# A change to a kernel

A Trainium2 kernel in raw Bass. Each change is traced through the code before it is run; then its result is given, and at the end why.

## The inputs

From the reference program:

~~~python
D_MODEL = 1024
BATCH = 1
SEQ = 1024
DEPTH = 2
N_MEM = 256
HEAD_DIM = 64
N_DIL_HEADS = 12
DIL_WIDTH = N_DIL_HEADS * HEAD_DIM
DIL_PATTERNS = ((128, 1), (512, 4), (2048, 16))
BLOCK = 128
N_SGU_GROUPS = 12
SGU_GROUP_DIM = 64
SGU_WIDTH = N_SGU_GROUPS * SGU_GROUP_DIM
CHUNK = 128
N_MEM_HEADS = 4
MEM_WIDTH = N_MEM_HEADS * HEAD_DIM
MIX_WIDTH = DIL_WIDTH + MEM_WIDTH
D_FF = ((-(-8 * D_MODEL // 3) + 255) // 256) * 256
DN_ALPHA = (2 * DEPTH) ** 0.25
DN_BETA = (8 * DEPTH) ** -0.25
N_A = (DEPTH + 1) // 2
N_B = DEPTH // 2
IN_A = 3 * DIL_WIDTH + MEM_WIDTH
IN_B = 2 * SGU_WIDTH + MEM_WIDTH
LN_EPS = 1e-5
kernel_name = "hybrid_dilated_gmlp_memory_deepnorm"
_drawn_inputs = setup_inputs
def setup_inputs(seed: int = 0) -> dict:
    key = jax.random.key(seed)
    ks = jax.random.split(key, 18)
    f32 = jnp.float32
    D = D_MODEL
    def nrm(k, shape, scale):
        return jax.random.normal(k, shape, f32) * scale
    return {
        "x": nrm(ks[0], (BATCH, SEQ, D), 1.0),
        "mem": nrm(ks[1], (BATCH, N_MEM, D), 1.0),
        "a_w_in": nrm(ks[2], (N_A, D, IN_A), D ** -0.5),
        "b_w_in": nrm(ks[3], (N_B, D, IN_B), D ** -0.5),
        "sgu_ln_g": 1.0 + nrm(ks[4], (N_B, SGU_WIDTH), 0.02),
        "sgu_ln_b": nrm(ks[5], (N_B, SGU_WIDTH), 0.02),
        "sgu_w_s": nrm(ks[6], (N_B, N_SGU_GROUPS, CHUNK, CHUNK), CHUNK ** -0.5),
        "sgu_b_s": 1.0 + nrm(ks[7], (N_B, N_SGU_GROUPS, CHUNK), 0.02),
        "w_mem_kv": nrm(ks[8], (DEPTH, D, 2 * MEM_WIDTH), D ** -0.5),
        "w_out": nrm(ks[9], (DEPTH, MIX_WIDTH, D), DN_BETA * MIX_WIDTH ** -0.5),
        "ln_mix_g": 1.0 + nrm(ks[10], (DEPTH, D), 0.02),
        "ln_mix_b": nrm(ks[11], (DEPTH, D), 0.02),
        "w_gate": nrm(ks[12], (DEPTH, D, D_FF), D ** -0.5),
        "w_up": nrm(ks[13], (DEPTH, D, D_FF), D ** -0.5),
        "w_down": nrm(ks[14], (DEPTH, D_FF, D), DN_BETA * D_FF ** -0.5),
        "ln_ffn_g": 1.0 + nrm(ks[15], (DEPTH, D), 0.02),
        "ln_ffn_b": nrm(ks[16], (DEPTH, D), 0.02),
    }
def setup_inputs(seed=0):
    import zlib
    import numpy as np
    out = dict(_drawn_inputs(seed))
    spreads = {}
    factors = {}
    for name, (base, spread) in spreads.items():
        noise = np.random.default_rng([zlib.crc32(name.encode()), seed]).standard_normal(out[name].shape)
        drawn = base * np.exp(spread * noise) if base else spread * noise
        out[name] = __import__('jax').numpy.asarray(drawn.astype(out[name].dtype))
    for name, factor in factors.items():
        out[name] = (out[name] * factor).astype(out[name].dtype)
    return out
~~~

## The kernel

This version passes the check below. Parts that the changes do not touch are left out, as marked.

~~~python
import numpy as np
import concourse.bass as bass
import concourse.mybir as mybir
F32 = mybir.dt.float32
F32R = mybir.dt.float32r
ALU = mybir.AluOpType
ACT = mybir.ActivationFunctionType
P = 128
S = 1024
D = 1024
M = 256
HD = 64
NT = S // P
KT = D // P
DIL_W = 768
# ... lines 16 to 19 left out
NG = DIL_W // HD
NF = FF // P
NS = NF - 4
NCONV = 2
# ... lines 24 to 27 left out
UNITS_BEFORE_LAST = EARLY + DOWNS * NP
UNITS_OF_FFN = UNITS_BEFORE_LAST + 16
# ... lines 30 to 32 left out
UNIT = 1024
WS = 6
RS = 2
# ... lines 36 to 44 left out
A_XTH, A_XTL, A_XR = 0, 32 * KB, 64 * KB
A_WH, A_WL, A_RAW = 96 * KB, 120 * KB, 144 * KB
A_MV, A_MO, A_X = 152 * KB, 176 * KB, 184 * KB
# ... lines 48 to 57 left out
    return bias.astype(np.float32), np.eye(P, dtype=np.float32)
def build(nc, a, out):
    base = -(-nc.sbuf_base // 64) * 64
    def at(name, shape, dt, off):
        return nc.alloc_sbuf_tensor_at(name, shape, dt, offset=base + off)
    sems = {}
    def sem(name):
        if name not in sems:
            sems[name] = nc.alloc_semaphore(name)
        return sems[name]
    XTh = at("XTh", [P, KT, S], F32R, A_XTH)
    XTl = at("XTl", [P, KT, S], F32R, A_XTL)
    XR = at("XR", [P, NT, D], F32, A_XR)
    Wh = at("Wh", [P, WS, UNIT], F32R, A_WH)
    Wl = at("Wl", [P, WS, UNIT], F32R, A_WL)
    raw = at("raw", [P, RS, UNIT], F32, A_RAW)
# ... lines 74 to 88 left out
    MO = at("MO", [P, NMP, S], F32, A_MO)
# ... lines 90 to 95 stand in the diff
        Vs = at("aVs", [P, 12, 2, P], F32R, A_XR + 16 * KB)
        Ks = [[at(f"aK{hd}{i}", [P, 512], F32R, off) for i, off in enumerate(
            (w + 20 * KB + 512, A_XR + (28 + 2 * hd) * KB, A_MV + (20 + 2 * hd) * KB))]
# ... lines 99 to 123 left out
    WSh = at("WSh", [P, NG, P], F32R, A_X)
    WSl = at("WSl", [P, NG, P], F32R, A_X + 6 * KB)
    wsraw = at("wsraw", [P, NG, P], F32, A_X + 12 * KB)
# ... lines 127 to 174 left out
    ident = small("ident", [P, P])
# ... lines 176 to 184 left out
    zcol = small("zcol", [P, 1])
    rden = small("rden", [P, 4])
    tick = small("tick", [P, 16])
    warm = small("warm", [P, 1])
    ps = nc.alloc_psum_tensor("ps", [P, 8 * 512], F32)
    def bank(b, n=512, off=0):
        return ps[:, 512 * b + off:512 * b + off + n]
    def cols(w, c0):
        return w[:, bass.ds(c0, P)].rearrange("(k p) c -> p k c", p=P)
    def load(sp, u, src, width=P):
        if not (isinstance(u, int) and u < RS):
            sp.wait_ge(split_done, u - RS + 1)
        slot = load.turn % RS
        load.turn += 1
        dst = raw[:, slot, :]
        if len(src.shape) == 3:
            dst = dst.rearrange("p (k c) -> p k c", c=width)
        sp.dma_start(dst, src).then_inc(raw_landed[slot], 16)
    load.turn = 0
    split_done = sem("split_done")
    raw_landed = [sem(f"raw_landed{i}") for i in range(RS)]
# ... lines 206 to 210 left out
    def letters(p):
        return "qkv" if p >= NMP else "kqv"
# ... lines 213 to 218 left out
        for L in range(2):
# ... lines 220 to 242 left out
        for L in range(2):
# ... lines 244 to 248 left out
    def split(pool, u, before=None, dst=None):
        slot, turn = slot_of(u), u % RS
        high, low = (Wh[:, slot, :], Wl[:, slot, :]) if dst is None else dst
# ... lines 252 to 282 left out
        low = VEl[0][:, :, cs] if k < 4 else VEl[k // 2 - 1][:, :, k % 2 * P:k % 2 * P + P]
# ... lines 284 to 310 left out
        return M if kind == "mem" else P * (tile_of(n)[0] + 1)
    def items(kind):
        found = []
        for s in range(8):
            nk = 2 if kind == "mem" else 2 * (s // 2) + 2
# ... lines 316 to 328 left out
    ITEMS = [sum(len(items(kind_of(x))) for x in range(g)) for g in range(len(PAIRS) + 1)]
# ... lines 330 to 355 left out
    def at_(name, value=None):
        s = sem(f"att_{name}")
        return s if value is None else (s, value)
# ... lines 359 to 389 left out
        if (what, g, h) in BANK1:
# ... lines 391 to 393 left out
        if (what, g, h) in BANK1:
# ... lines 395 to 403 left out
    def spread(what, g, h, first, parts, begun=0):
# ... lines 405 to 454 left out
    def leads(L):
# ... lines 456 to 459 left out
        for q, (g, x) in enumerate(steps):
            its = [j for j, (g2, i) in enumerate(seq) if g2 == g and items(kind_of(g))[i][0] == x]
            while done < len(steps) and done - q <= (1 if steps[done] == (8, 4) else LEAD[kind_of(steps[done][0])]):
# ... lines 463 to 469 left out
                else:
# ... lines 471 to 476 stand in the diff
        if k0 == 0:
# ... lines 478 to 488 stand in the diff
            else:
                xh, xl = XTh[:, k, h * 512:h * 512 + 512], XTl[:, k, h * 512:h * 512 + 512]
            mm = three(bank(proj_bank(g, what, h), n), wh, wl, xh, xl, k == 0, k == KT - 1)
        if k1 == KT:
            mm.then_inc(at_(f"{what}_proj"), 1)
# ... lines 494 to 500 left out
        for what, g, h, k0, k1 in steps:
# ... lines 502 to 525 left out
        for what, g, h, k0, k1 in steps:
# ... lines 527 to 552 left out
    def turn_probs_pe(pe, g, i):
        kind, it = kind_of(g), items(kind_of(g))[i]
        s, lo, first, last = it
        gi = ITEMS[g] + i
# ... lines 557 to 566 left out
    def pv_pe(pe, g, i):
        kind, it, bf = kind_of(g), items(kind_of(g))[i], buf(g)
        s, lo, first, last = it
        gi = ITEMS[g] + i
# ... lines 571 to 579 left out
        if (g, c) == (8, 1) and first and hd == 0:
            pe.wait_ge(*at_("k_low", 2 * (KV[9] + 1)))
        dst = bank(6 + C % 2, 2 * P, 256 * hd)
        b = pt_block(gi)
        for k in range(2):
            V = bf.Vs[:, v_slot(g, lo + k), hd, :]
            ends = last and k == 1
            cols = slice(0, b + 3, b + 2) if ends and kind == "dil" else slice(b + 2 * k, b + 2 * k + 2)
# ... lines 588 to 590 left out
    def recip_pe(pe, g, c):
# ... lines 592 to 594 left out
        for q in range(2):
            mm = nc.tensor.transpose(bank(6 + C % 2, P, q * P), RB[:, q, :, :].rearrange("p a d -> p (a d)"), ident[:, :])
        mm.then_inc(at_("rden_turned"), 1)
    def attention_pe(pe, L, ready=lambda g, i: None):
        seq = stream(L)
        begin, soon, early, late = leads(L)
        for g, n in begin:
            scores_pe(pe, g, n)
# ... lines 603 to 609 stand in the diff
                ready(g, i)
                one, two = split_steps(plan(g, i))
                if L == 0:
                    for i4, k in BEFORE_SCORES.get(j - len(seq), ()):
                        first_piece_pe(pe, 0, i4, k)
                for t in early[j]:
                    scores_pe(pe, *t)
                turn_probs_pe(pe, g, i)
                for t in soon[j]:
                    scores_pe(pe, *t)
            if L == 0:
                for i4, k in BESIDE.get(j - len(seq), ()):
                    first_piece_pe(pe, 0, i4, k)
            if closing(L, j - RECIP_AT):
                recip_pe(pe, *closing(L, j - RECIP_AT))
            if L == 0 and j == len(seq) + RECIP_AT - 1:
                first_piece_pe(pe, 0, 1, 3)
                first_piece_pe(pe, 1, 0, 0)
                first_piece_pe(pe, 1, 1, 0)
            if L == 1 and j - len(seq) in TAIL_FILLS and j > len(seq):
                vfill_pe(pe, TAIL_FILLS[j - len(seq)], 0, KT)
            if j < len(seq):
                fill_pe(pe, one)
                for t in late[j]:
                    scores_pe(pe, *t)
            if 1 <= j <= len(seq):
                pv_pe(pe, *seq[j - 1])
            if j < len(seq):
                fill_pe(pe, two)
            if L == 1 and j == len(seq):
                vfill_pe(pe, TAIL_FILLS[0], 0, KT)
            if L == 0 and j == len(seq):
                for i4, k in ((0, 2), (1, 2), (0, 3)):
                    first_piece_pe(pe, 0, i4, k)
    def q_again(g, h):
        return at_(f"q_again{h}", 2 + 32 * g)
    def q_act(act, g, h):
# ... lines 647 to 650 left out
        for hd in range(2):
            nc.scalar.activation(bf.Qh[own(hd), hd, cs], b[own(hd), :], ACT.Copy, scale=QSCALE).then_inc(at_("q_high"), 1)
        for hd in range(2):
            act.wait_ge(*at_("q_high", 2 * rank(g, "q", h) + hd + 1))
            if g in (0, 8):
                nc.scalar.activation(bf.Qh[other(hd), hd, cs], bf.Qh[own(hd), hd, cs].bitcast(F32),
                                     ACT.Copy).then_inc(at_(f"q_again{h}"), 16 if g else 1)
            else:
                act.dma_start(bf.Qh[other(hd), hd, cs].bitcast(F32), bf.Qh[own(hd), hd, cs].bitcast(F32)).then_inc(at_(f"q_again{h}"), 16)
    def k_act(act, g, h):
# ... lines 661 to 663 left out
        for hd in range(2):
            nc.scalar.activation(buf(g).K(g, hd, h)[own(hd), 0:n], b[own(hd), :], ACT.Copy).then_inc(at_("k_high"), 1)
    def v_act(act, g, h):
        n = proj_cols(g, "v")
        act.wait_ge(*at_("v_proj", rank(g, "v", h) + 1))
        nc.scalar.activation(buf(g).vT[:, 0:n], bank(proj_bank(g, "v", h), n), ACT.Copy).then_inc(at_("v_copied"), 1)
    def v_high_act(act, g, h):
        m = proj_cols(g, "v") // P
# ... lines 672 to 677 stand in the diff
        return step[0] == "take"
    def evacuate_act(act, steps):
        for what, g, h, k0, k1 in steps:
            if what == "turn":
# ... lines 682 to 694 left out
    def pt_high_act(act, g, i):
        gi = ITEMS[g] + i
        act.wait_ge(*at_("turned", gi + 1))
        if gi >= 2:
            act.wait_ge(*at_("pv", gi - 1))
        n = len(blocks(kind_of(g), items(kind_of(g))[i]))
        b = pt_block(gi)
        nc.scalar.activation(PTh[:, b:b + n, :], bank(4 + gi % 2, n * P).rearrange("p (k q) -> p k q", q=P),
                             ACT.Copy).then_inc(at_("pt_high"), 1)
    def rden_act(act, g, c):
# ... lines 705 to 708 left out
        src = rden[:, 0:4].rearrange("p (h i) -> p i h", h=2).unsqueeze(3).to_broadcast([P, 2, 2, HD])
        nc.scalar.activation(RB[:, :, :, :], src, ACT.Copy).then_inc(at_("rden"), 1)
    def o_copy_act(act, g, c):
        C = 4 * g + c
        act.wait_ge(*at_("pv", ITEMS[g] + item_of(kind_of(g), 2 * c + 1) + 1))
        for hd in range(2):
            nc.scalar.activation(Ob[own(hd), :], bank(6 + C % 2, 256, 256 * hd)[other(hd), :],
                                 ACT.Copy).then_inc(at_("o_copied"), 1)
# ... lines 717 to 726 stand in the diff
                row_high_act(act, ROW_HIGHS[j - len(seq)])
# ... lines 728 to 759 left out
    def v_dve(dve, g, h):
# ... lines 761 to 763 left out
        src = bank(proj_bank(g, "v", h), m * P).rearrange("p (t a d) -> p t a d", a=2, d=HD)
# ... lines 765 to 771 left out
        for what, g, h, k0, k1 in steps:
# ... lines 773 to 795 left out
    def pt_low_dve(dve, g, i):
        gi = ITEMS[g] + i
# ... lines 798 to 829 left out
    def attention_dve(dve, L):
        seq = stream(L)
        begin, soon, early, late = leads(L)
# ... lines 833 to 840 stand in the diff
            if closing(L, j - 2) and closing(L, j - 2) not in ENDS:
# ... lines 842 to 845 left out
            if j < len(seq) and kind_of(g) == "mem":
# ... lines 847 to 868 left out
    def turn_pe(pe, g, t, src, nk=KT, bb=0, after=None):
        if t >= 2:
            pe.wait_ge(*g("xt_low", t - 1 if after is None else after))
        b = bb + 2 * (t % 2)
        for k in range(nk):
            mm = nc.tensor.transpose(bank(b + k // 4, P, (k % 4) * P), src(k), ident[:, :])
        mm.then_inc(g("xt_turned"), 1)
    def columns(x):
        return lambda k: x[:, k * P:(k + 1) * P]
# ... lines 878 to 890 stand in the diff
        return 4 + n % 4
    def acc_pe(pe, g, c, u, lhs, rhs, ready, after=None, tiles=range(NT), halves=range(2)):
        pe.wait_ge(split_done, u + len(rhs))
        for t in tiles:
            ready(t)
            for h in halves:
                n = 2 * t + h
                if not (isinstance(c, int) and c * 16 + n < 4):
                    pe.wait_ge(*g("added", first_unit(g, c) + n - 3 + g.credit))
# ... lines 900 to 915 left out
                nc.vector.tensor_tensor(x, x, bank(4 + n % 4), ALU.add).then_inc(g("added"), 1)
# ... lines 917 to 936 left out
        b, before = row_bank(g, j)
# ... lines 938 to 955 left out
        nc.scalar.activation(row_f32(g, j), bank(row_bank(g, j)[0]), ACT.Identity, bias=gcol[:, 1, k:k + 1],
                             scale=gcol[:, 0, k:k + 1]).then_inc(g("affine"), 1)
# ... lines 958 to 972 left out
        if g is gf[1] and t in DVE_SHIFT:
# ... lines 974 to 1071 left out
    def load_cols(eng, g, gain, shift):
        with nc.allow_non_contiguous_dma(reason="1024 gains and shifts, once"):
            for i, w in enumerate((gain, shift)):
                eng.dma_start(gcol[:, i, :], w.rearrange("(k p) -> p k", p=P)).then_inc(g("col_landed"), 16)
    def load_row(eng, g, w, dst):
        n = w.shape[0]
        eng.dma_start(dst, w.rearrange("(a n) -> a n", a=1).to_broadcast([P, n])).then_inc(g("gb_landed"), 16)
# ... lines 1079 to 1081 left out
    class Names:
        def __init__(self, phase, rises=(), layer=0, credit=0):
            self.phase, self.rises, self.layer, self.credit = phase, dict(rises), layer, credit
        def __call__(self, name, value=None):
            s = sem(f"{self.phase}_{name}")
            return s if value is None else (s, value + self.layer * self.rises.get(name, 0))
# ... lines 1088 to 1090 left out
    OUT = {**NORM, "gained": 2 * NT, "shifted": 2 * NT, "product": 28, "added": 32}
    MUL = {"prod": 7 * NS, "low": 7 * NS, "high": 7 * NS, "sum": 4 * NS, "tmp": 3 * NS, "comb": 3 * NS,
           "silu": 2 * NS, "gated": 2 * NS, "left_high": 8 * NP, "left_made": 11 * NP,
           "right_high": 7 * NP, "right_made": 11 * NP, "row0_landed": 16 * NP, "row1_landed": 16 * NP,
           "gate0_landed": 16 * NS, "gate1_landed": 16 * NS, "up_landed": 16 * NS,
           "t_high": 16, "t_low": 16, "t_raw": 16, "half": 4, "kept": 4, "joined": 6}
# ... lines 1097 to 1103 stand in the diff
    def ffn_slots(L):
        return [slot_of(U_FFN[L] + j) for j in range(6)]
    def ffn_pe(pe, L, c, first, last):
# ... lines 1107 to 1114 left out
        def products(tiles, after=None):
            acc_pe(pe, g, LAST if last else 0, u + 4,
                   lambda k, t: (hidh[:, k, t * P:(t + 1) * P], hidl[:, k, t * P:(t + 1) * P]), down, ready, after, tiles)
        def halves(units):
            for k in range(2):
                pe.wait_ge(*g("hid_low", c * 4 + 3 + k + 2))
                for n in units:
                    t, h = n // 2, n % 2
                    if k == 0:
                        pe.wait_ge(*g("added", UNITS_BEFORE_LAST + n - 3 + g.credit))
# ... lines 1125 to 1187 left out
        if last and L == 0:
# ... lines 1189 to 1210 stand in the diff
        act.wait_ge(*g("gated", c * 4 + i - 2 + 1 + 2))
# ... lines 1212 to 1216 left out
    def ffn_high(act, L, c, i):
        g = gf[L]
        h, m = i // 2, i % 2
        act.wait_ge(*g("gated", c * 4 + i + 1 + 2))
        if c == 1 and i == 0:
            act.wait_ge(*g("product", down_units(NP - 1) + 16))
        nc.scalar.activation(hidh[:, m, h * 512:(h + 1) * 512], hid[:, i % 2, :], ACT.Copy).then_inc(g("hid_high"), 1)
# ... lines 1224 to 1232 left out
        nc.vector.tensor_tensor(hid[:, i % 2, :], silu[:, i % 2, :], up, ALU.mult).then_inc(g("gated"), 1)
# ... lines 1234 to 1248 left out
    def block_of(x, b):
        k0, h = {11: (0, 0), 12: (0, 1), 21: (4, 0), 22: (4, 1)}[b]
        return lambda k: x[:, k0 + k, 512 * h:512 * h + 512]
    def right(n):
        if n in Th:
            return lambda k: (Th[n][:, k, :], Tl[n][:, k, :])
        high, low = block_of(XTh, 12 if n == 1 else n), block_of(XTl, 12 if n == 1 else n)
# ... lines 1256 to 1286 left out
    def t_dve(dve, L, n, k):
        high, low = right(n)(k)
# ... lines 1289 to 1298 left out
    def mul_prod(pe, L, b, w, n, start=False):
# ... lines 1300 to 1330 left out
    def tile_pe(pe, L, p, j, first=False, second=False):
# ... lines 1332 to 1346 left out
        mul_prod(pe, L, 0, 1, 11, start=True)
        pe.wait_ge(*g("low", 7 * s + 2))
        pe.wait_ge(*(gf[L]("gated", 4 + 2) if first and not j else g("comb", 3 * s - 2)))
        mul_prod(pe, L, 1, 2, 21, start=True)
# ... lines 1351 to 1358 left out
        mul_prod(pe, L, 2, 4, 1, start=True)
# ... lines 1360 to 1380 left out
    def pair_pe(pe, L, p, first=False, second=False):
# ... lines 1382 to 1386 left out
    def high_act(act, L, s, w, first=False):
# ... lines 1388 to 1399 left out
    def tmp_act(act, L, s, i, first=False):
# ... lines 1401 to 1421 left out
    def left_act(act, L, p, n, first=False):
# ... lines 1423 to 1442 left out
    def right_act(act, L, p, d, first=False):
# ... lines 1444 to 1455 left out
    def pair_act(act, L, p, first=False, last=False):
# ... lines 1457 to 1573 left out
    def mul_sums_pool(pool, L, s, last=True):
# ... lines 1575 to 1581 left out
    def pair_pool(pool, L, p, first=False, last=False):
# ... lines 1583 to 1660 left out
    def comb_dve(dve, L, s, i):
# ... lines 1662 to 1664 left out
        src = tmp[(0, 2, 1)[i]][:, :]
        dst = bank(3) if i == 1 else src
        nc.vector.tensor_tensor(dst, src, bank((1, 2, 2)[i]), ALU.add).then_inc(g("comb"), 1)
    def mul_gated(dve, L, p, j, i, first=False):
# ... lines 1669 to 1686 left out
        nc.vector.tensor_tensor(dst, tmp[i][:, :], up, ALU.mult).then_inc(g("gated"), 1)
    def left_sum_dve(dve, L, p, n, first=False):
# ... lines 1689 to 1703 left out
    def left_low_dve(dve, L, p, n, first=False):
# ... lines 1705 to 1707 left out
    def down_dve(dve, L, p, d, units=range(4)):
# ... lines 1709 to 1712 left out
            nc.vector.tensor_tensor(x, x, bank(4 + i), ALU.add).then_inc(gf[L]("added"), 1)
    def pair_dve(dve, L, p, first=False):
# ... lines 1715 to 1860 left out
        before = {6: 1, 2: 0, 3: 2, 5: 6, 4: 3}.get(d)
# ... lines 1862 to 1867 left out
        mm = three(bank(first_bank(d, i)), XTh[:, k, ts], XTl[:, k, ts], rh, rl, opens and q == 0, last, onto=not opens)
# ... lines 1869 to 1894 left out
                    nc.vector.scalar_tensor_tensor(x, x, ALPHA, p, ALU.mult, ALU.add).then_inc(go[0]("added"), 1)
                else:
                    dve.wait_ge(*go[0]("added", first_count({1: 0, 2: 6, 5: 2 if t < 4 else 3}[d], i)))
                    nc.vector.tensor_tensor(x, x, p, ALU.add).then_inc(go[0]("added"), 1)
# ... lines 1899 to 1948 left out
            act.wait_ge(sem("landed4"), 48)
# ... lines 1950 to 1968 left out
    def low0_by(eng, unit, n, c):
        high, low = split_place0(n, c)
# ... lines 1971 to 1993 left out
            eng.wait_ge(sem("landed4"), 48)
# ... lines 1995 to 2022 left out
    def high_low0_pool(pool, n, c):
        high, x = split_place0(n, c)[0], split_source0(n, c)
# ... lines 2025 to 2197 left out
                nc.vector.scalar_tensor_tensor(x, x, ALPHA, p, ALU.mult, ALU.add).then_inc(go[1]("added"), 1)
            else:
                dve.wait_ge(*go[1]("added", 4 * TO.index(TO[d]) + i + 1))
                nc.vector.tensor_tensor(x, x, p, ALU.add).then_inc(go[1]("added"), 1)
# ... lines 2202 to 2250 left out
    def low7_dve(dve, n, c):
        high, low = half_place(n, c)
        dve.wait_ge(*half_high(n, c))
        nc.vector.tensor_tensor(low, half_source(n, c), high.bitcast(F32), ALU.subtract).then_inc(half_low(n, c)[0], 1)
    def right_low7_pool(pool, d, c):
        high, low = right_of(d, c)
# ... lines 2257 to 2339 left out
    gvp, gup, gsg = Names("vproj"), Names("uproj"), Names("sgu")
    def wide_pe(pe, g, n, k0=0, k1=KT):
# ... lines 2342 to 2372 left out
    def over(i):
        return sgb[:, i, :].rearrange("p (j c) -> p j c", c=M)
# ... lines 2375 to 2390 stand in the diff
                if i >= 4:
                    pe.wait_ge(*gsg("gate", i - 3))
                three(bank(4 + i % 4), WSh[:, i, :], WSl[:, i, :],
                      VSh[:, i % 2, :, :].rearrange("p a b -> p (a b)"),
                      VSl[:, i % 2, :, :].rearrange("p a b -> p (a b)"), True, True).then_inc(gsg("spatial"), 1)
        for n in range(3 * NT):
# ... lines 2397 to 2402 left out
            if n == 4:
                pe.wait_ge(*gsg("ws_low", 1))
# ... lines 2405 to 2412 left out
    def sgu_turn(pe, i):
        t = tile_at(i)
        pe.wait_ge(*gsg("gate", NG))
        pe.wait_ge(*gup("gated", 2 * NT + i + 1))
# ... lines 2417 to 2421 left out
    def sgu_act(act):
        act.wait_ge(*at_("raw_copied", NV))
        values = V.rearrange("p j t c -> p (j t c)")[:, 0:NV * M]
        nc.scalar.activation(values, values, ACT.Gelu_apprx_tanh).then_inc(gvp("gelu"), 1)
        for n in range(NV, 3 * NT):
            act.wait_ge(*gvp("product", n + 1))
# ... lines 2428 to 2441 stand in the diff
                act.wait_ge(*gsg("stats", t0 + 4))
                nc.scalar.activation(rstd[:, t0:t0 + 4], mv[:, t0:t0 + 4, 1], ACT.Sqrt,
                                     bias=eps[:, 0:1]).then_inc(gsg("root"), 1)
        def gelu(n):
            act.wait_ge(*gup("product", n + 1))
            if n >= 2:
                act.wait_ge(*gup("gated", n - 1))
            nc.scalar.activation(ub[:, n % 2, :], bank(n % 4, M), ACT.Gelu_apprx_tanh).then_inc(gup("gelu"), 1)
# ... lines 2450 to 2471 left out
        def turn(i):
            t, ks = tile_at(i), split_ks(i)
            ts, src = slice(t * P, (t + 1) * P), turned(i, DIL_W // P, 4)
            act.wait_ge(*gup("xt_turned", i + 1))
            nc.scalar.activation(V[:, :, t, :].rearrange("p j (k q) -> p j k q", q=P),
                                 src.rearrange("p (j k) q -> p j k q", k=2), ACT.Copy).then_inc(gup("kept"), 1)
            nc.scalar.activation(XTh[:, ks[0]:ks[-1] + 1, ts], src[:, ks[0]:ks[-1] + 1, :], ACT.Copy
                                 ).then_inc(gup("xt_high"), 1)
            nc.scalar.activation(XTh[:, 6:8, ts], MO[:, :, ts], ACT.Copy).then_inc(gup("mo_high"), 1)
# ... lines 2481 to 2487 left out
        turn(NT - 2)
        for c in range(2):
            high7_act(act, 2, c)
        turn(NT - 1)
    def sgu_dve(dve):
        for n in range(3 * NT):
# ... lines 2494 to 2503 stand in the diff
                if t % 4 == 3:
# ... lines 2505 to 2527 left out
        def gated(n):
# ... lines 2529 to 2531 left out
            nc.vector.tensor_tensor(x, x, ub[:, n % 2, :], ALU.mult).then_inc(gup("gated"), 1)
# ... lines 2533 to 2547 left out
        def turn(i):
            t, ks = tile_at(i), split_ks(i)
            ts, rows_k = slice(t * P, (t + 1) * P), slice(ks[0], ks[-1] + 1)
            dve.wait_ge(*gup("xt_high", i + 1))
            nc.vector.tensor_tensor(XTl[:, rows_k, ts], turned(i, DIL_W // P, 4)[:, rows_k, :],
                                    XTh[:, rows_k, ts].bitcast(F32), ALU.subtract).then_inc(gup("xt_low"), 1)
# ... lines 2554 to 2558 left out
        for n in range(5, 3 * NT):
            gated(n)
            if n >= 2 * NT + 2:
                turn(n - 2 * NT - 2)
        turn(NT - 2)
        seven_dve(dve, 0, range(2))
        turn(NT - 1)
        sum7_tile_dve(dve, 3)
# ... lines 2567 to 2597 stand in the diff
            load(sp, 43, cols(kv, MEM_W + P))
            load(sp, 44, cols(w[1], wq + P))
            load(sp, 45, cols(kv, MEM_W))
            load(sp, 46, cols(kv, 0))
            load(sp, 47, cols(kv, P))
            for j in range(2):
                load(sp, VUNITS[j], cols(w[1], wv + j * P))
            sp.wait_ge(*gf[0]("xt_low", 2 * KT))
# ... lines 2606 to 2613 left out
        def first_blocks():
            def both(dst, b, landed):
                for c in range(2):
                    sp.dma_start(dst[:, c, :].rearrange("p (k c) -> p k c", c=512), first_block(b, c)
                                 ).then_inc(sem(landed), 16)
# ... lines 2619 to 2726 left out
    def _(pool):
        nc.gpsimd.memset(zcol[:, :], 0.0).then_inc(sem("zcol_set"), 1)
        pool.wait_ge(sem("zcol_set"), 1)
# ... lines 2730 to 2733 left out
        def ffn_units(L):
            for j in range(4):
                split(pool, U_FFN[L] + j)
            pool.wait_ge(*go[L]("xt_low", KT))
            gains_pool(pool, go[L], range(4))
            pool.wait_ge(*go[L]("xt_low", 2 * KT))
# ... lines 2740 to 2753 left out
        split(pool, 42, gf[0]("gate", 4 * NCONV - 1))
        split(pool, 43, gf[0]("product", UNITS_BEFORE_LAST), (QEh[:, :], QEl[:, :]))
        pool.wait_ge(*gf[0]("hid_low", 4 * NCONV + 2))
# ... lines 2757 to 2763 stand in the diff
        pool.wait_ge(*gf[0]("xt_low", 2 * KT))
# ... lines 2765 to 2778 left out
        pool.wait_ge(*gsg("v_low", NG))
# ... lines 2780 to 2782 left out
        ffn_units(1)
# ... lines 2784 to 2822 stand in the diff
                pe.wait_ge(*gm[1]("xt_low", 2))
                for j in (KT + 2, KT + 3):
                    row_turn(pe, gf[0], j, LAST)
                proj_pe(pe, "k", 8, 0, 0, KT)
# ... lines 2827 to 2856 left out
            ffn_pe(pe, L, 1, False, True)
# ... lines 2858 to 2882 stand in the diff
                first_act(act)
# ... lines 2884 to 2891 left out
            nc.scalar.activation(gb[:, 1, :], gb[:, 1, :], ACT.Copy, scale=ALPHA).then_inc(go[L]("gb_scaled"), 1)
# ... lines 2893 to 2915 left out
            pair_last_act(act, L)
# ... lines 2917 to 2923 stand in the diff
            norm_act(act, gf[L], range(4))
            ffn_high(act, L, 1, 2)
            if L == 0:
                for j in range(KT):
                    row_act(act, gf[0], j)
                nc.scalar.activation(warm[:, :], zcol[:, :], ACT.Silu)
            ffn_silu(act, L, 1, 3)
            ffn_high(act, L, 1, 3)
            if L == 0:
                act.wait_ge(*gf[0]("hid_low", 4 * NCONV + 2))
                load_row(act, gf[0], a["ln_ffn_b"][0], b_mem[:, 0, :])
# ... lines 2935 to 2944 stand in the diff
                        k_act(act, 8, 0)
# ... lines 2946 to 2951 left out
    def _(dve):
        def clear_queries():
            nc.vector.memset(Buf0.Ql[0][HD:P, :].bitcast(F32), 0.0).then_inc(at_("cleared"), 1)
            nc.vector.memset(Buf0.Ql[1][0:HD, :].bitcast(F32), 0.0).then_inc(at_("cleared"), 1)
        nc.vector.memset(eps[:, :], EPS).then_inc(sem("eps_set"), 1)
# ... lines 2957 to 2970 stand in the diff
            attention_dve(dve, L)
# ... lines 2972 to 2976 left out
            if L == 0:
                dve.sem_inc(gf[L]("gated"), 2)
                dve.sem_inc(gf[L]("hid_low"), 2)
                dve.sem_inc(gf[L]("added"), 4)
# ... lines 2981 to 3027 left out
                    final_dve(dve, q)
# ... lines 3029 to 3035 stand in the diff
                        dve.wait_ge(*at_("cleared_again", 2))
                        q_dve(dve, 8, 0)
                    if j == KT + 3:
# ... lines 3039 to 3051 stand in the diff
    out = nc.dram_tensor("out_0", (1, S, D), F32, kind="ExternalOutput").ap()
    build(nc, a, out)
    r = run_bass_kernel_spmd(nc, [{f"in_{n}": v for n, v in arrays.items()}], core_ids=[0])
    return r.results[0]["out_0"]
~~~

## The check

Each version is built for the chip and then run in the instruction-level simulator with its race detector on. The run must end, and the outputs must be finite and agree with the reference within bounds. A version can fail by a data race, a semaphore race, a deadlock, NaN or inf, wrong values, a read of memory that it has not written, or a refusal by the build. The simulator fills memory that was never written with NaN and refuses most reads of bytes that still belong to an earlier tile.

## Change 1, to the kernel above

~~~diff
--- before.py
+++ after.py
@@ -90,6 +90,7 @@
     memTh = at("memTh", [P, KT, M], F32R, A_MV)
     memTl = at("memTl", [P, KT, M], F32R, A_MV + 8 * KB)
     memraw = at("memraw", [P, 2, D], F32, A_MV + 16 * KB)
+    xs = at("xs", [P, 2, KT, 512], F32, A_XR)
     class Buf0:
         Qh = at("aQh", [P, 2, S], F32R, A_XR)
         Ql = [at(f"aQl{hd}", [P, S], F32R, A_XR + (8 + 4 * hd) * KB) for hd in range(2)]
@@ -471,6 +472,12 @@
                     late[its[0]] += [one, two]
                 done += 1
         return [(steps[0][0], 0), (steps[0][0], 1)], soon, early, late
+    def ready_at(what, g, h, k):
+        if (what, g, h) == ("k", 0, 0) and k % 4 == 0:
+            return gm[0]("xt_low", k // 4 + 1)
+        if (what, g) == ("q", 0) and (h, k) in [piece[:2] for piece in X_PIECES]:
+            return gi("xt_low", [piece[:2] for piece in X_PIECES].index((h, k)) + 1)
+        return None
     def proj_pe(pe, what, g, h, k0, k1):
         u = weight_unit(g, what, h)
         n = proj_cols(g, what)
@@ -478,11 +485,11 @@
             pe.wait_ge(split_done, u + 1)
             if bank_user(what, g, h):
                 pe.wait_ge(*evacuated(*bank_user(what, g, h)))
-            if (what, g, h) == ("q", 0, 1):
-                pe.wait_ge(*gi("xt_low", NT))
             if (what, g, h) == ("q", 8, 1):
                 pe.wait_ge(*gf[0]("xt_low", 2 * KT))
         for k in range(k0, k1):
+            if ready_at(what, g, h, k):
+                pe.wait_ge(*ready_at(what, g, h, k))
             wh, wl = wtile(slot_of(u), k)
             if n == M:
                 xh, xl = memTh[:, k, :], memTl[:, k, :]
@@ -603,7 +610,7 @@
         if L == 1:
             proj_pe(pe, "v", 9, 0, 0, KT)
         else:
-            proj_pe(pe, "v", 0, 0, 3, KT)
+            proj_pe(pe, "v", 0, 0, 0, KT)
         for j in range(len(seq) + 4):
             if j < len(seq):
                 g, i = seq[j]
@@ -672,6 +679,8 @@
         t = v_slot(g, 4 * h)
         src = bank(proj_bank(g, "v", h), m * P).rearrange("p (t a d) -> p t a d", a=2, d=HD)
         act.wait_ge(*at_("v_turned", rank(g, "v", h) + 1))
+        if (g, h) == (0, 0):
+            act.wait_ge(*gi("xt_low", X_PARTS))
         for hd in range(2):
             nc.scalar.activation(buf(g).Vs[:, t:t + m, hd, own(hd)], src[:, :, hd, :], ACT.Copy).then_inc(at_("v_high"), 1)
     def taken(step):
@@ -717,10 +726,10 @@
     def attention_act(act, L):
         seq = stream(L)
         begin, soon, early, late = leads(L)
-        if L == 0:
-            turn_act(act, gi, 7, bb=x_banks(7))
         for g, n in begin:
             exp_act(act, g, n)
+        if L == 0:
+            x_high_act(act, 4)
         v_act(act, 9 * L, 0)
         for j in range(len(seq) + 1):
             if L == 0 and j - len(seq) in ROW_HIGHS:
@@ -833,8 +842,8 @@
         for g, n in begin:
             logits_dve(dve, g, n)
         if L == 0:
-            for t in (6, 7):
-                turn_dve(dve, gi, t, bb=x_banks(t))
+            for i in (3, 4):
+                x_low_dve(dve, i)
         for j in range(len(seq) + 4):
             if j < len(seq):
                 g, i = seq[j]
@@ -878,13 +887,33 @@
     def turned(t, nk, bb):
         b = bb + 2 * (t % 2)
         return ps[:, 512 * b:512 * b + nk * P].rearrange("p (k q) -> p k q", q=P)
-    def turn_act(act, g, t, nk=KT, bb=0, high=XTh):
-        act.wait_ge(*g("xt_turned", t + 1))
-        nc.scalar.activation(high[:, 0:nk, t * P:(t + 1) * P], turned(t, nk, bb), ACT.Copy).then_inc(g("xt_high"), 1)
-    def turn_dve(dve, g, t, nk=KT, bb=0, high=XTh, low=XTl):
-        dve.wait_ge(*g("xt_high", t + 1))
-        nc.vector.tensor_tensor(low[:, 0:nk, t * P:(t + 1) * P], turned(t, nk, bb),
-                                high[:, 0:nk, t * P:(t + 1) * P].bitcast(F32), ALU.subtract).then_inc(g("xt_low"), 1)
+    X_PIECES = ((0, 0, 2), (0, 2, 5), (0, 5, 8), (1, 0, 4), (1, 4, 8))
+    X_PARTS = len(X_PIECES)
+    def x_piece(x, i):
+        h, k0, k1 = X_PIECES[i]
+        return x[:, k0:k1, 512 * h:512 * h + 512]
+    def x_f32(i):
+        h, k0, k1 = X_PIECES[i]
+        return xs[:, h, k0:k1, :]
+    def x_high_act(act, i):
+        act.wait_ge(sem(f"landed{i}"), 16)
+        nc.scalar.activation(x_piece(XTh, i), x_f32(i), ACT.Copy).then_inc(gi("xt_high"), 1)
+    def x_low_dve(dve, i):
+        dve.wait_ge(*gi("xt_high", i + 1))
+        nc.vector.tensor_tensor(x_piece(XTl, i), x_f32(i), x_piece(XTh, i).bitcast(F32),
+                                ALU.subtract).then_inc(gi("xt_low"), 1)
+    def mem_f32(L, t):
+        return memraw[:, 1 - t if L else t, :].rearrange("p (k c) -> p k c", c=M)
+    def mem_load(eng, L, t):
+        eng.dma_start(mem_f32(L, t), a["memT"][512 * t:512 * t + 512, :].rearrange("(k p) c -> p k c", p=P)
+                      ).then_inc(sem(f"landed{X_PARTS + t}"), 16)
+    def mem_high_act(act, L, t):
+        act.wait_ge(sem(f"landed{X_PARTS + t}"), 64 if L else 16)
+        nc.scalar.activation(memTh[:, 4 * t:4 * t + 4, :], mem_f32(L, t), ACT.Copy).then_inc(gm[L]("xt_high"), 1)
+    def mem_low_dve(dve, L, t):
+        dve.wait_ge(*gm[L]("xt_high", t + 1))
+        nc.vector.tensor_tensor(memTl[:, 4 * t:4 * t + 4, :], mem_f32(L, t),
+                                memTh[:, 4 * t:4 * t + 4, :].bitcast(F32), ALU.subtract).then_inc(gm[L]("xt_low"), 1)
     def first_unit(g, c):
         return UNITS_BEFORE_LAST if g in gf and isinstance(c, int) and c == LAST else 16 * c
     def acc_bank(g, c, n):
@@ -1097,7 +1126,7 @@
     FFN = {**NORM, "product": UNITS_OF_FFN, "added": UNITS_OF_FFN,
            **{x: 4 * NCONV for x in ("gate", "up", "silu", "gated", "hid_high", "hid_low")}}
     gi = Names("in")
-    gm = [Names("memory", {"xt_turned": 2, "xt_high": 2, "xt_low": 2}, L) for L in range(2)]
+    gm = [Names("memory", {"xt_high": 2, "xt_low": 2}, L) for L in range(2)]
     go = [Names("out", OUT, L) for L in range(2)]
     gf = [Names("ffn", FFN, L, 4) for L in range(2)]
     gs = [Names("mul", MUL, L) for L in range(2)]
@@ -1189,22 +1218,11 @@
             pe.wait_ge(*g("gated", c * 4 + 2 + 1 + 2))
             pe.wait_ge(*g("xt_low", KT))
             proj_pe(pe, "q", 8, 0, 0, KT)
-            products(range(4, NT), after_last)
+            products(range(4, NT))
         else:
             if last:
                 halves(range(8, 12))
             products(range(6, NT) if last else range(NT))
-    def after_last(t):
-        if t == 5:
-            turn_memory_pe(nc.tensor, 0)
-    def turn_memory_pe(pe, t):
-        if t == 0:
-            for i in range(X_PARTS, X_PARTS + 2):
-                pe.wait_ge(sem(f"landed{i}"), 64)
-            pe.wait_ge(*gf[0]("gated", 4 * NCONV + 2))
-        else:
-            pe.wait_ge(*gf[0]("added", UNITS_OF_FFN - 2 + gf[0].credit))
-        turn_pe(pe, gm[1], t, columns(memraw[:, 1 - t, :]), bb=1 + t)
     def ffn_silu(act, L, c, i):
         g = gf[L]
         act.wait_ge(*g("gate", c * 4 + i + 1))
@@ -2375,16 +2393,9 @@
     def value_gelu(n):
         return gvp("gelu", 1 if n < NV else n - NV + 2)
     MIX_AT = {4: (0, 1, 2, 3), 5: (4, 5), 6: (6, 7), 7: (8, 9), 8: (10, 11)}
-    def turn_ws(pe):
-        pe.wait_ge(*gsg("lower", 1))
-        for i in range(NG):
-            mm = nc.tensor.transpose(bank(4 + i // 4, P, (i % 4) * P), wsraw[:, i, :], ident[:, :])
-        mm.then_inc(gsg("ws_turned"), 1)
     def sgu_pe(pe):
         for n in range(NV, 3 * NT):
             wide_pe(pe, gvp, n)
-            if n == 15:
-                turn_ws(pe)
         def mix(heads):
             for i in heads:
                 pe.wait_ge(*gsg("v_low", i + 1))
@@ -2428,14 +2439,15 @@
             nc.scalar.activation(channels(n), bank(n % 4, M), ACT.Gelu_apprx_tanh).then_inc(gvp("gelu"), 1)
             if n == NV:
                 act.wait_ge(*at_("mixed", 40))
-                act.dma_start(wsraw[:, :, :], a["sgu_w_s"][0].rearrange("g t s -> t g s")).then_inc(sem("landed4"), 16)
+                act.dma_start(wsraw[:, :, :], a["wsT"]).then_inc(sem("landed4"), 16)
                 with nc.allow_non_contiguous_dma(reason="1536 biases, once"):
                     act.dma_start(bst[:, :], a["sgu_b_s"][0].rearrange("g t -> t g")).then_inc(gsg("bs_landed"), 16)
-            if n == 16:
-                act.wait_ge(*gsg("ws_turned", 1))
+            if n == 15:
+                act.wait_ge(*gsg("lower", 1))
                 act.wait_ge(*gf[0]("shifted", NT))
-                nc.scalar.activation(WSh[:, :, :], ps[:, 2048:2048 + NG * P].rearrange("p (g t) -> p g t", t=P),
-                                     ACT.Copy).then_inc(gsg("ws_high"), 1)
+                nc.scalar.activation(WSh[:, :, :], wsraw[:, :, :], ACT.Copy).then_inc(gsg("ws_high"), 1)
+            if n == 17:
+                act.wait_ge(*gsg("ws_low", 1))
                 load_gb(act, gsg, a["sgu_ln_g"][0], a["sgu_ln_b"][0], sgb)
             if n >= 2 * NT and n % 4 == 3:
                 t0 = n % NT - 3
@@ -2494,10 +2506,9 @@
             j, t = n // NT, n % NT
             dve.wait_ge(*value_gelu(n))
             nc.vector.bn_stats(st[:, t, j, :], channels(n)).then_inc(gsg("partial"), 1)
-            if n == 16:
+            if n == 15:
                 dve.wait_ge(*gsg("ws_high", 1))
-                nc.vector.tensor_tensor(WSl[:, :, :], ps[:, 2048:2048 + NG * P].rearrange("p (g t) -> p g t", t=P),
-                                        WSh[:, :, :].bitcast(F32), ALU.subtract).then_inc(gsg("ws_low"), 1)
+                nc.vector.tensor_tensor(WSl[:, :, :], wsraw[:, :, :], WSh[:, :, :].bitcast(F32), ALU.subtract).then_inc(gsg("ws_low"), 1)
             if j == 2:
                 dve.wait_ge(*gsg("partial", n + 1))
                 nc.vector.bn_aggr(mv[:, t, :], st[:, t, :, :].rearrange("p a b -> p (a b)")).then_inc(gsg("stats"), 1)
@@ -2567,31 +2578,34 @@
     def sgu_start(pool):
         pool.wait_ge(sem("landed4"), 64)
         nc.gpsimd.affine_select(out=wsraw[:, :, :], in_=wsraw[:, :, :], compare_op=ALU.is_ge, fill=0.0, base=0,
-                                pattern=[[0, NG], [-1, P]], channel_multiplier=1).then_inc(gsg("lower"), 1)
+                                pattern=[[0, NG], [1, P]], channel_multiplier=-1).then_inc(gsg("lower"), 1)
     def sgu_pool(pool):
         for t in range(NT // 2):
             pool.wait_ge(*gsg("gained", t + 1))
             nc.gpsimd.tensor_tensor(value_rows(t), value_rows(t), over(1), ALU.add).then_inc(gsg("shifted"), 1)
-    X_FROM = [0, 1, 2, 4, 6, 8]
-    X_BANK = [0, 4, 0, 4, 6, 0, 4, 6]
-    X_AFTER = [0, 0, 1, 2, 2, 3, 4, 5]
-    def x_banks(t):
-        return X_BANK[t] - 2 * (t % 2)
-    X_PARTS = len(X_FROM) - 1
     block = nc.Block()
     block.__enter__()
     @block.sync
     def _(sp):
         w = [a["a_w_in"][0], a["b_w_in"][0]]
+        def x_load(pieces):
+            for i in pieces:
+                h, k0, k1 = X_PIECES[i]
+                sp.dma_start(x_f32(i), a["xT"][k0 * P:k1 * P, 512 * h:512 * h + 512].rearrange(
+                    "(k p) c -> p k c", p=P)).then_inc(sem(f"landed{i}"), 16)
         def mem_units():
             for p in range(NMP):
                 src = {"q": cols(w[0], 3 * DIL_W + p * P), "k": cols(a["w_mem_kv"][0], p * P),
                        "v": cols(a["w_mem_kv"][0], MEM_W + p * P)}
                 for j in range(3):
+                    load(sp, 3 * p + j, src[letters(p)[j]])
+                    if (p, j) == (0, 0):
+                        for t in range(2):
+                            mem_load(sp, 0, t)
                     if (p, j) == (0, 1):
-                        load.turn += 1
-                    else:
-                        load(sp, 3 * p + j, src[letters(p)[j]])
+                        x_load(range(3))
+                    if (p, j) == (0, 2):
+                        x_load(range(3, X_PARTS))
         def second_units():
             kv, wq, wv = a["w_mem_kv"][1], 2 * DIL_W, DIL_W
             load(sp, 42, cols(w[1], wq))
@@ -2757,7 +2771,7 @@
         for u in (44, 45, 46):
             split(pool, u)
         nc.gpsimd.memset(Buf1.Ql[0][:, :].bitcast(F32), 0.0).then_inc(at_("cleared_again"), 1)
-        pool.wait_ge(*gm[1]("xt_turned", 1))
+        pool.wait_ge(*gm[1]("xt_low", 1))
         nc.gpsimd.memset(Buf1.Ql[1][:, :].bitcast(F32), 0.0).then_inc(at_("cleared_again"), 1)
         split(pool, 47)
         pool.wait_ge(*at_("v_proj", made("v", 9, 0) + 1))
@@ -2784,39 +2798,15 @@
         norm_pool(pool, gf[1], range(NT), last=True)
     @block.tensor
     def _(pe):
+        proj_pe(pe, "k", 0, 0, 0, KT)
+        proj_pe(pe, "q", 0, 0, 0, KT)
         pe.wait_ge(sem("const_landed"), 16)
-        def turn_x(t):
-            if t in X_FROM:
-                pe.wait_ge(sem(f"landed{X_FROM.index(t)}"), 16)
-            turn_pe(pe, gi, t, columns(XR[:, t, :]), bb=x_banks(t), after=X_AFTER[t])
-        def ready_first(g, i):
-            if (g, i) == (0, 0):
-                pe.wait_ge(*gi("xt_low", 7))
-        for t in range(2):
-            pe.wait_ge(sem(f"landed{X_PARTS + t}"), 16)
-            turn_pe(pe, gm[0], t, columns(memraw[:, t, :]), bb=4)
-        turn_x(0)
-        pe.wait_ge(*gm[0]("xt_low", 1))
-        turn_x(1)
-        pe.wait_ge(*gm[0]("xt_low", 2))
-        proj_pe(pe, "k", 0, 0, 0, KT)
-        for t in range(2, 6):
-            if t == 4:
-                pe.wait_ge(*at_("k_low", 2))
-            turn_x(t)
-        pe.wait_ge(*gi("xt_low", 4))
-        proj_pe(pe, "q", 0, 0, 0, KT)
-        turn_x(6)
-        turn_x(7)
-        proj_pe(pe, "v", 0, 0, 0, 3)
         for L in range(2):
             if L == 0:
-                attention_pe(pe, 0, ready_first)
+                attention_pe(pe, 0)
             else:
                 pe.wait_ge(*gf[0]("gated", 4 * NCONV + 2))
-                proj_pe(pe, "q", 9, 0, 0, 3)
-                turn_memory_pe(pe, 1)
-                proj_pe(pe, "q", 9, 0, 3, 6)
+                proj_pe(pe, "q", 9, 0, 0, 6)
                 for j in (KT, KT + 1):
                     row_turn(pe, gf[0], j, LAST)
                 proj_pe(pe, "q", 9, 0, 6, KT)
@@ -2858,25 +2848,16 @@
     @block.scalar
     def _(act):
         act.dma_start(ident[:, :], a["c_ident"]).then_inc(sem("const_landed"), 16)
-        mem = a["mem"][0].rearrange("(t p) d -> p t d", p=P)
+        act.wait_ge(sem("zcol_set"), 1)
+        nc.scalar.activation(warm[:, :], zcol[:, :], ACT.Copy)
         for t in range(2):
-            act.dma_start(memraw[:, t, :], mem[:, t, :]).then_inc(sem(f"landed{X_PARTS + t}"), 16)
-        for i in range(X_PARTS):
-            if i == 2:
-                act.dma_start(raw[:, 1, :].rearrange("p (k c) -> p k c", c=P), cols(a["a_w_in"][0], 3 * DIL_W)
-                              ).then_inc(raw_landed[1], 16)
-            act.dma_start(XR[:, X_FROM[i]:X_FROM[i + 1], :],
-                          a["x"][0, P * X_FROM[i]:P * X_FROM[i + 1], :].rearrange("(t p) d -> p t d", p=P)
-                          ).then_inc(sem(f"landed{i}"), 16)
-        for t in range(2):
-            turn_act(act, gm[0], t, bb=4, high=memTh)
-        for t in range(2):
-            turn_act(act, gi, t, bb=x_banks(t))
+            mem_high_act(act, 0, t)
+        for i in range(2):
+            x_high_act(act, i)
         k_act(act, 0, 0)
-        for t in range(2, 6):
-            turn_act(act, gi, t, bb=x_banks(t))
+        x_high_act(act, 2)
         q_act(act, 0, 0)
-        turn_act(act, gi, 6, bb=x_banks(6))
+        x_high_act(act, 3)
         for L in range(2):
             attention_act(act, L)
             if L == 0:
@@ -2917,7 +2898,7 @@
             act.wait_ge(*gf[L]("product", UNITS_BEFORE_LAST))
             if L == 0:
                 for t in range(2):
-                    act.dma_start(memraw[:, 1 - t, :], mem[:, t, :]).then_inc(sem(f"landed{X_PARTS + t}"), 16)
+                    mem_load(act, 1, t)
             else:
                 load_gb(act, gf[1], a["ln_ffn_g"][1], a["ln_ffn_b"][1], gb)
             ffn_silu(act, L, 1, 2)
@@ -2935,10 +2916,10 @@
                 q_act(act, 8, 0)
                 norm_act(act, gf[0], range(4, NT - 1))
                 act.wait_ge(*gf[0]("product", UNITS_OF_FFN))
-                turn_act(act, gm[1], 0, bb=1, high=memTh)
+                mem_high_act(act, 1, 0)
                 root_act(act, gf[0], NT - 1)
                 normalise_act(act, gf[0], NT - 1)
-                turn_act(act, gm[1], 1, bb=2, high=memTh)
+                mem_high_act(act, 1, 1)
                 for j in range(KT, 2 * KT):
                     row_act(act, gf[0], j)
                     if j == KT + 3:
@@ -2957,14 +2938,12 @@
         for pt in (PTh, PTl):
             nc.vector.memset(pt[:, 0, :].bitcast(F32), 0.0).then_inc(at_("cleared"), 1)
         for t in range(2):
-            turn_dve(dve, gm[0], t, bb=4, high=memTh, low=memTl)
-        for t in range(2):
-            turn_dve(dve, gi, t, bb=x_banks(t))
+            mem_low_dve(dve, 0, t)
+        for i in range(2):
+            x_low_dve(dve, i)
         k_dve(dve, 0, 0)
-        for t in range(2, 6):
-            turn_dve(dve, gi, t, bb=x_banks(t))
-            if t == 3:
-                clear_queries()
+        x_low_dve(dve, 2)
+        clear_queries()
         dve.wait_ge(*at_("cleared", 4))
         q_dve(dve, 0, 0)
         for L in range(2):
@@ -3029,7 +3008,7 @@
             else:
                 norm_dve(dve, gf[0], LAST, range(4, NT))
                 for t in range(2):
-                    turn_dve(dve, gm[1], t, bb=1 + t, high=memTh, low=memTl)
+                    mem_low_dve(dve, 1, t)
                 for j in range(KT, 2 * KT):
                     row_dve(dve, gf[0], j)
                     if j == KT + 5:
@@ -3039,13 +3018,16 @@
                         k_dve(dve, 8, 0)
                 v_dve(dve, 8, 0)
     block.__exit__(None, None, None)
-_INS = ["x", "mem", "a_w_in", "b_w_in", "sgu_ln_g", "sgu_ln_b", "sgu_w_s", "sgu_b_s", "w_mem_kv", "w_out",
+_INS = ["x", "a_w_in", "b_w_in", "sgu_ln_g", "sgu_ln_b", "sgu_b_s", "w_mem_kv", "w_out",
         "ln_mix_g", "ln_mix_b", "w_gate", "w_up", "w_down", "ln_ffn_g", "ln_ffn_b"]
 def kernel(**inputs):
     import concourse.bacc as bacc
     from concourse.bass_utils import run_bass_kernel_spmd
     nc = bacc.Bacc("TRN2", target_bir_lowering=False, num_devices=1, dynamic_dma_scratch_size=SCRATCH)
     arrays = {n: np.ascontiguousarray(inputs[n]) for n in _INS}
+    arrays["xT"] = np.ascontiguousarray(inputs["x"][0].T)
+    arrays["memT"] = np.ascontiguousarray(inputs["mem"][0].T)
+    arrays["wsT"] = np.ascontiguousarray(np.transpose(inputs["sgu_w_s"][0], (2, 0, 1)))
     arrays.update(zip(("c_bias", "c_ident"), tables()))
     a = {n: nc.dram_tensor(f"in_{n}", v.shape, mybir.dt.from_np(v.dtype), kind="ExternalInput").ap()
          for n, v in arrays.items()}
~~~

### Trace

1. Hunks in order.
 - `xs` [P,2,8,512] F32 is added at A_XR.
 - `ready_at` gives `proj_pe` waits per k; v(0,0) is now projected whole inside `attention_pe`.
 - `v_high_act` gains a wait on `in_xt_low` 5. `attention_act` and `attention_dve` split the last x pieces.
 - `turn_act` and `turn_dve` give way to x and mem piece helpers. The `gm` rises lose `xt_turned`.
 - The layer 1 memory transposes leave `ffn_pe`.
 - `wsraw` comes from `wsT`; the ws transposes go and the WSh/WSl splits move to n == 15. The sgb load moves to n == 17 and the `affine_select` pattern changes sign.
 - SP issues the x and mem loads, pool waits `gm[1] xt_low` 1, and the start of the PE, ACT and DVE programs changes.
 - Host inputs `xT`, `memT`, `wsT` replace `mem` and `sgu_w_s`.

2. Shapes. `xs` takes 2*8*512*4 = 32 KB, exactly A_XR 64 KB to A_WH 96 KB. Piece 0 is xs[:,0,0:2,:], bytes 0-4 KB; piece 2 is k 5-8, 10-16 KB; piece 3 is 16-24 KB; piece 4 is 24-32 KB. The source `a["xT"][k0*P:k1*P, 512h:...]`, rearranged to (p,k,c), has the same shape. `memT` is [1024,256]; 512 rows give [128,4,256], matching a `memraw` row of 1024 floats. The layout is memTh[p,k,c] = mem[c, 128k+p], what the transposes made. Closed.

3. Is each XT column block ready before PE reads it? k(0,0) waits `gm[0] xt_low` 1 at k=0 and 2 at k=4; `mem_low_dve(0,t)` raises it once per four k. q(0,0) waits 1, 2, 3 at k=0, 2, 5; q(0,1) waits 4 at k=0 and 5 at k=4. These match the indices of X_PIECES. The low split itself waited for `xt_high`, so the high half is covered. If `fill_pe` splits q(0,1) at another k, the waits still sit inside the k loop. v(0,0) is a memory value with n == M and reads memTh, covered by k(0,0)'s wait.

4. Does Buf0 overwrite `xs` before it is read? Qh is 0-8 KB. `q_act(0,0)` depends on q(0,0), which needs `xt_low` 3, so every h=0 piece has been read by both ACT and DVE. Ql is 8-16 KB. `clear_queries()` on DVE follows `x_low_dve(dve, 2)`, whose wait `xt_high` 3 covers ACT's read. DVE's own read precedes its memset on the strict FIFO queue; the Trainium skill says the next Vector op starts once the pipe empties, and its warning concerns read-after-write, while this is a write after a read. Vs is 16-28 KB, over pieces 3 and 4; the new wait `gi("xt_low", X_PARTS)` stands before the first `v_high` copy.

5. Ks has choices at A_XR + 28/30 KB (piece 4), at A_MV + 20/22 KB (`memraw` slot 1) and at `w`. Which one does `k_act(0,0)` use? The method K is left out. The old program ran `k_act(0,0)` ahead of `turn_x(7)`, which read x at A_XR 28-32 KB, so the passing code cannot have used that choice. If it is the `memraw` one, k(0,0) waits `gm[0] xt_low` 2, after both readers. A later pair could land on piece 4; ACT's `v_high` wait for 5 guards that only if (0,0)'s copy comes before that k. V of pair 0 is needed by `pv_pe` at j == 1, so it should be early, but the order of the steps is left out. Small residue.

6. Start deadlock? ACT: two mem highs, x 0 and 1, k, x 2, q, x 3. DVE: two mem lows, x 0 and 1, k, x 2, clear, q. PE: k then q. q's last pieces need x 2, which ACT issues after `k_act`; `k_act` needs only the k projection. DVE then runs the begin logits, x 3 and x 4; ACT runs the begin exps, x 4, `v_act`. The begin items are query tiles 0 and 1, in h=0. `v_high_act` then waits for 5, which DVE reaches without it. ACT's wait on `zcol_set` is met by pool's first instruction. No cycle.

7. PSUM. The old `X_BANK` transposes are gone, so banks 0, 4 and 6 have fewer users. The removed `k_low` 2 wait and `ready_first` guarded transposes. `turn_x(6)` wrote banks 4 and 5 directly after q(0,0), so q(0,0) does not sit there. k(0,0) appears to sit in bank 6 or 7 and is evacuated before any score can run. `bank_user` waits are kept. `const_landed` now follows two projections that do not read `ident`; the first transposes come later.

8. SP loads. Old unit 1 was loaded by ACT while `load.turn` was bumped; now `load` handles it in slot 1 and `raw_landed[1]` gets the same count. Unit 2 waits `split_done` 1. X_PARTS stays 5, so `landed4` still totals 64 for `sgu_start`, and `landed5` and `landed6` still get 16 at the start and 16 in layer 1, with ACT waiting for the full 64 that PE waited for.

9. Layer 1 memory. `mem_load(act, 1, t)` fills `memraw[:, 1-t]` at the old place. The reads move from PE to ACT and DVE, later. Who overwrites slot 1? Pool's `memset(Buf1.Ql[1])` was gated by `xt_turned` 1 and now by `xt_low` 1, after both readers. Slot 0 was read by PE late, with q(9,0) under way; nothing printed overwrites it before `xt_low` 2, which k(8,0) waits for. `q_act(act, 8, 0)` already came ahead of that old read, so its target does not overlap.

10. Does the later pool wait make a cycle? Pool needs `mem_low_dve(1,0)`, after `norm_dve(range(4, NT))`, which needs FFN products and ACT. Those products precede PE's use of unit 47. DVE's `cleared_again` 2 wait comes inside the KT loop, after both mem lows. ACT's `mem_high_act(1,0)` follows `q_act(8,0)`, whose unit 42 was split earlier. Order holds on the printed lines; the inside of the norm helpers is left out.

11. Spatial weights. `wsT` is (s,g,t), so partition is s. The affine value is t - s >= 0 with `[1, P]` and multiplier -1, keeping s <= t; before it was t - s with partition t. The same triangle is kept. ACT at n == 15 waits `lower` 1 and `shifted` NT, then copies `wsraw`. DVE at n == 15 waits `ws_high` 1 and reads `wsraw`. `load_gb(..., sgb)` may share bytes with `wsraw`; it now waits `ws_low` 1, which DVE gives without needing gelu 16 or 17. No cycle.

12. Names. `v_high_act` has no local `gi`, unlike `pv_pe`, and `ready_at` has none either, so both reach the `Names("in")` object. Removed names (`turn_act`, `xt_turned` for `gm`, `a["mem"]`, `a["sgu_w_s"]`) have no use left in printed lines.

13. Weighing. No fault follows from the printed lines. The riskiest new access is DVE's late read of xs pieces 3 and 4 under Vs and Ks, closed for Vs by `act.wait_ge(*gi("xt_low", X_PARTS))`. The remaining doubt is a race over an overlay whose step order is left out, next a cycle through pool's later wait. The forecast is a pass.

Verdict before the run: it passes the check (chance of passing: 83 in 100).

### Result

The version failed with a data race.

~~~text
RaceCondition: Single-core race (core 0)
WRITE(aQl0_79) without proper synchronization with prior op READ(xs_77) which is DVE instruction #7, but this WRITE is only synchronized with DVE instructions through #5.
Prior Instruction I-15642 : DVE TensorTensor wait:S[in_xt_high]>=2 out=[dt.float32r@XTl_50_set+2048:[[8192, 128], [1024, 3], [1, 512]]] in=[dt.float32@xs_77_set+1024:[[8192, 128], [1, 1536]], dt.float32@XTh_49_set+2048:[[8192, 128], [1024, 3], [1, 512]]] op=AluOpType.subtract  update:S[in_xt_low]++1
Current Instruction I-15649 : DVE Memset out=[dt.float32@aQl0_79_set+65536:[[1024, 64], [1, 1024]]] mode=Const constant=0  update:S[att_cleared]++1
~~~

## Why change 1 failed

Another version passed the same check. Against the failing version:

~~~diff
--- before.py
+++ after.py
@@ -2943,6 +2943,7 @@
             x_low_dve(dve, i)
         k_dve(dve, 0, 0)
         x_low_dve(dve, 2)
+        dve.wait_ge(*gi("xt_low", 3))
         clear_queries()
         dve.wait_ge(*at_("cleared", 4))
         q_dve(dve, 0, 0)
~~~

`x_low_dve(dve, 1)` reads `xs[:, 0, 2:5, :]`, elements 1024 to 2560, or bytes 4 to 10 KB past `A_XR`. `clear_queries()` then memsets `Buf0.Ql[0][HD:P, :]`, which lies at 8 to 12 KB, so 8 to 10 KB overlap on partitions 64 to 127.

Both are DVE instructions, and the checker wants a semaphore even there. The last wait before the memset is `x_low_dve(dve, 2)` on `in_xt_high` 3. ACT raises that after `k_act(act, 0, 0)`, hence after k(0,0), which waited for memory `xt_low` 2. The chain proves nothing past the two `mem_low_dve` operations, which fits "through #5", with pieces 0 and 1 as #6 and #7.

Piece 2, at 10 to 16 KB, was equally unordered. `dve.wait_ge(*gi("xt_low", 3))` needs all three subtracts complete, so it truly orders both memsets.

The rule, as the message applies it, is that DVE program order alone does not order a write after a read. For the chip, the Trainium skill gives DVE a strict FIFO, and its model holds an instruction whose output starts in another quadrant until all earlier ones finish. The first memset starts at partition 64 after an output at 0, and the second returns to 0. By that model the chip is safe and only the checker objects; not run on a chip.

The trace in hindsight. Step 4 went wrong: "DVE's own read precedes its memset on the strict FIFO queue". It reached the right kind of pair, DVE's own read of `xs` and its memset, though it named only `x_low_dve(dve, 2)` and the message names the read by `x_low_dve(dve, 1)`. It then closed them on hardware behaviour, assuming that the race detector accepts same-engine order for a write after a read. The printed code showed that no semaphore raised by `x_low_dve` is waited for before `clear_queries()`.

The removed code pointed the same way. `turn_dve` read PSUM, and the readers of `XR` were PE transposes. Through `xt_turned` and `xt_high`, DVE's wait for `xt_high` 4 covered tiles 2 and 3, the 8 to 16 KB that the memsets overwrite. The change made DVE itself a reader of those bytes, and no wait replaced that protection.

Step 2 listed pieces 0, 2, 3 and 4 but omitted piece 1, the one reported. Step 13 ranked pieces 3 and 4 as riskiest, which missed the h=0 pieces under `Ql`. Step 5's doubt about the `Ks` overlay is not a fault in the passing version, which has the same overlay and passed.

To carry over. When a change makes an engine read a buffer directly that it later overwrites through an alias, look for a semaphore wait covering that engine's own read; this checker does not count DVE program order, even where the chip's hold model would protect the write.
